# A change to a kernel

A Trainium2 kernel in raw Bass. Each change is traced through the code before it is run; then its result is given, and at the end why.

## The inputs

From the reference program:

~~~python
D_MODEL = 1024
BATCH = 1
SEQ = 256
DEPTH = 2
DEC_BATCH = 8
DEC_SEQ = 8
PAST_LEN = 2048
PAGE_SIZE = 128
N_A_LAYERS = DEPTH // 2
N_B_LAYERS = DEPTH - N_A_LAYERS
SSM_EXPAND = 2
D_INNER = SSM_EXPAND * D_MODEL
SSM_HEAD_DIM = 64
SSM_HEADS = D_INNER // SSM_HEAD_DIM
SSM_GROUPS = 8
SSM_HEADS_PER_GROUP = SSM_HEADS // SSM_GROUPS
D_STATE = 128
CONV_W = 4
CONV_DIM = D_INNER + 2 * SSM_GROUPS * D_STATE
IN_PROJ_DIM = D_INNER + CONV_DIM + SSM_HEADS
SSD_CHUNK = 128
HEAD_DIM = 64
DIL_PATTERNS = ((128, 1), (512, 4), (2048, 16))
N_DIL = len(DIL_PATTERNS)
HEADS_PER_BRANCH = D_MODEL // (2 * HEAD_DIM)
KV_PER_BRANCH = 2
Q_PER_KV = HEADS_PER_BRANCH // KV_PER_BRANCH
N_Q_HEADS = N_DIL * HEADS_PER_BRANCH
N_KV_HEADS = N_DIL * KV_PER_BRANCH
ATTN_OUT_DIM = HEADS_PER_BRANCH * HEAD_DIM
WIN_MAX = max(w for w, _ in DIL_PATTERNS)
WIN_BUF = min(WIN_MAX, PAST_LEN)
ROPE_DIM = HEAD_DIM // 4
ROPE_THETA = 500000.0
Q_BLOCK = 128
PEER_HEADS = 8
PEER_N_KEYS = 128
~~~

The reference program's inputs, by name, type and shape:

~~~text
x_prompt: float32 [1, 256, 1024]
x_sample: float32 [8, 8, 1024]
state_conv: float32 [1, 8, 3, 4096]
state_ssm: float32 [1, 8, 32, 64, 128]
cache_k: float32 [8, 2048, 6, 64]
cache_v: float32 [8, 2048, 6, 64]
p_prompt: float32 [2, 1, 256, 256]
p_sample: float32 [2, 8, 8, 256]
norm_mix: float32 [2, 1024]
norm_ffn: float32 [2, 1024]
norm_ple: float32 [2, 1024]
ssm_w_in: float32 [1, 1024, 6176]
ssm_conv_w: float32 [1, 4, 4096]
ssm_conv_b: float32 [1, 4096]
ssm_dt_bias: float32 [1, 32]
ssm_a_log: float32 [1, 32]
ssm_d: float32 [1, 32]
ssm_norm: float32 [1, 2048]
ssm_w_out: float32 [1, 2048, 1024]
kv_norm: float32 [1024]
w_kv: float32 [1024, 768]
k_norm: float32 [64]
w_q: float32 [1, 1024, 1536]
q_norm: float32 [1, 64]
w_o: float32 [1, 512, 1024]
peer_w_query: float32 [2, 1024, 2048]
peer_sub_keys: float32 [2, 2, 128, 128]
peer_u: float32 [2, 16384, 1024]
peer_v: float32 [2, 16384, 1024]
ple_w_proj: float32 [2, 256, 1024]
ple_w_gate: float32 [2, 1024, 1024]
~~~

## The kernel

This version passes the check below. Parts that the changes do not touch are left out, as marked.

~~~python
import numpy as np
import concourse.bass as bass
import concourse.mybir as mybir
from concourse.alu_op_type import AluOpType as ALU
from contextlib import ExitStack
ACT = mybir.ActivationFunctionType
AX = mybir.AxisListType
F32 = mybir.dt.float32
U32 = mybir.dt.uint32
I32 = mybir.dt.int32
D = 1024
KD = D // 128
NTOK = 320
ROWS = (128, 128, 64)
OFF = (0, 128, 256)
GROUP_TILES = {"P": (0, 1), "S": (2,)}
ALL = (0, 1, 2)
DEC_B, DEC_T, PAST = 8, 8, 2048
D_INNER, CONV_DIM, HEADS, GROUPS, HG, HP, NS = 2048, 4096, 32, 8, 4, 64, 128
XS_BLKS, CONV_BLKS = D_INNER // 128, CONV_DIM // 128
DT_COL = D_INNER + CONV_DIM
PK, PH, TOPK, EXPERTS = 128, 8, 16, 16384
# ... lines 23 to 27 left out
NW = 4
ARENA = 31744
C_ID, C_TRI, C_STRICT, C_TRIS, C_STRICTS, C_ONES, C_BM, C_ID2, C_IOTA, C_END = 0, 128, 256, 384, 448, 512, 640, 648, 712, 728
# ... lines 31 to 81 left out
    def mark(self, key=None, by=1):
        self.n += by
        if key is not None:
            self.counts[key] = self.n
        return self.sem, by
    def at(self, key):
        return self.sem, self.counts[key]
# ... lines 89 to 94 left out
def build(nc, I, O, counts):
# ... lines 96 to 98 left out
    with ctx:
        sb = lambda name, shape, dt=F32: ctx.enter_context(nc.sbuf_tensor(name, shape, dt))
# ... lines 101 to 107 left out
        cst = sb("cst", [128, C_END])
        h = sb("h", [128, 3, D])
        u = sb("u", [128, 3, D])
        uT = sb("uT", [128, 16, NTOK])
        wring = sb("wring", [128, NW, 2048])
# ... lines 113 to 139 left out
        def full(key):
            return bank_full[jobs[key][0]].sem, 1
        def full_at(key):
            b, n = jobs.get(key, (0, 1))
            return bank_full[b].sem, n
        def filled(eng, key):
            eng.wait_ge(*full_at(key))
            return banks[:, jobs.get(key, (0, 1))[0], :]
        def free(key):
            return bank_free[jobs.get(key, (0, 1))[0]].sem, 1
        def freed(key):
            b, n = jobs.get(key, (0, 1))
            return bank_free[b].sem, n
        def advance(steps, n=None):
            for _ in steps if n is None else range(n):
                if n is not None:
                    next(steps, None)
        loads = []
        load_index = {}
        def plan_weight(key, matrix, row0, col0, cols, rows=512):
            load_index[key] = len(loads)
            loads.append((matrix[row0:row0 + rows, col0:col0 + cols].rearrange("(k p) n -> p k n", p=128), rows // 128, cols))
        def plan_project(key, matrix, kchunks, cols):
            for n in range(cols // 512):
                for half in range(kchunks // 4):
                    plan_weight((key, n, half), matrix, half * 512, n * 512, 512)
        plan_project("z", I["w_in"], KD, D_INNER)
        for n in range(CONV_DIM // 512):
# ... lines 168 to 179 stand in the diff
                for half in range(2):
# ... lines 181 to 185 left out
        def slot_view(i):
            _, k, cols = loads[i]
            return wring[:, i % NW, 0:k * cols].rearrange("p (k n) -> p k n", k=k)
        def weight(pe, key, user):
            i = load_index[key]
            last_user[i] = user
            pe.wait_ge(w_ready[i % NW].sem, 16 * (i // NW + 1))
            return slot_view(i)
        load_sent = [0]
        def load_weights(sp, upto):
            while load_sent[0] < upto:
                i = load_sent[0]
                if i >= NW:
                    sp.wait_ge(*full_at(last_user[i - NW]))
                sp.dma_start(slot_view(i), loads[i][0]).then_inc(*w_ready[i % NW].mark(by=16))
                load_sent[0] += 1
# ... lines 202 to 207 left out
        ex = small[:, 680:968].rearrange("p (t g) -> p t g", t=3)
        ec = small[:, 968:1096].rearrange("p (k b) -> p k b", k=16)
# ... lines 210 to 216 stand in the diff
        xc = area(T0 + 1392, 8, NTOK)
# ... lines 218 to 229 left out
        hT = area(T0 + 3072, 8, 256)
        yt = area(T0 + 5120, 2, 256)
        ctm = area(T0 + 5632, 2, 8, 64)
        bm = area(T0 + 6656, 8, 128)
        hfin = area(T0 + 7680, 2, 256)
# ... lines 235 to 243 stand in the diff
        LEAD = 6
        COLS = 32
        BATCH = 16
        HPT = (8, 8, 4)
# ... lines 248 to 273 left out
        rotary = area(8256, 4, 30, 8)
# ... lines 275 to 281 stand in the diff
        sgate = area(10816, 512)
# ... lines 283 to 289 left out
        def chain_steps(t):
# ... lines 291 to 297 stand in the diff
        top_i = arena[:, SEL + 1088:SEL + 1152].bitcast(U32).rearrange("p (a b) -> p a b", a=4)
# ... lines 299 to 314 left out
        sk_raw = area(SEL + 5376, 2, 128)
        skT = area(SEL + 5632, 2, 128)
# ... lines 317 to 341 left out
        PLE_SLOT, KV_SLOT, MIX_SLOT, FFN_SLOT = 0, 1, 0, 1
# ... lines 343 to 350 left out
        hnew_out = [signal(f"state_stored{i}") for i in range(2)]
        hfin_out = [signal(f"final_state_stored{i}") for i in range(2)]
# ... lines 353 to 355 left out
        sk_in = signal("sub_keys_loaded")
# ... lines 357 to 368 left out
        act_done, dve_done, pool_done = signal("scalar_result"), signal("vector_result"), signal("pool_result")
        def stepper(eng, order):
            def s(ins, sig=None, key=None):
                sig = sig or order
                ins.then_inc(*sig.mark(key))
                eng.wait_ge(sig.sem, sig.n)
            def freeing(ins, key):
                ins.then_inc(*free(key))
                eng.wait_ge(*freed(key))
# ... lines 378 to 384 left out
        def spread(ap, n):
            return ap.unsqueeze(2).to_broadcast([ap.shape[0], ap.shape[1], n])
        def repeat(ap, n):
            return ap.unsqueeze(1).to_broadcast([ap.shape[0], n, ap.shape[1]])
        def heads(ap):
            return ap.rearrange("p (h d) -> p h d", d=64)
        PHASE_LEN = [sum(1 for _ in phase_blocks(ph)) for ph in range(7)]
# ... lines 392 to 397 stand in the diff
            def transposes(key, pieces):
                bank = claim(pe, key)
                for col, src in pieces:
                    r, c = src.shape[0], src.shape[-1]
                    mm = pe.transpose(bank[0:c, col:col + r], src, ident[0:r, 0:r])
                mm.then_inc(*full(key))
# ... lines 404 to 410 left out
            def norm_taken(key, tiles=ALL):
                for t in tiles:
                    for half in range(2):
                        pe.wait_ge(*freed(("uT", key, t, half)))
            def norm_transposes(key, tiles=ALL):
                norm_turns(key, tiles)
                norm_taken(key, tiles)
# ... lines 418 to 428 left out
            def project(key, nblocks, kchunks):
                for n in range(nblocks):
                    project_block(key, n, kchunks)
# ... lines 432 to 464 left out
            for q in range(8):
                for j in range(4):
                    pe.wait_ge(*pool_done.at(("newrow", 4 * q + j)))
                transposes(("newst", q), [(j * 128, newT[:, 4 * q + j, :]) for j in range(4)])
            def sample_turn(g):
                for i in range(2):
# ... lines 471 to 477 stand in the diff
                for i in range(2):
                    for q in range(2):
                        pe.wait_ge(*freed(("h0T", 2 * g + i, q)))
# ... lines 481 to 507 left out
            def scan_back(t, g):
# ... lines 509 to 523 left out
                if t < 2:
                    bank = claim(pe, ("state", t, g))
                    pe.matmul(bank[:, 0:256], btok[:, t, g * 128:(g + 1) * 128], xdtt[:, x, :], start=True, stop=True)\
                      .then_inc(*full(("state", t, g)))
                if GROUPS < step_of(t, g) <= 2 * GROUPS:
                    final_state(step_of(t, g) - 1 - GROUPS)
            def turn_rows(t):
                pe.wait_ge(*dve_done.at(("ynorm", t)))
# ... lines 532 to 537 stand in the diff
            pe.wait_ge(*dve_done.at("da"))
# ... lines 539 to 553 left out
            for n in range(3 * GROUPS):
                if n >= 2 * GROUPS:
                    sample_turn(n - 2 * GROUPS)
                if n + 1 < 3 * GROUPS:
                    scan_front(*divmod(n + 1, GROUPS))
# ... lines 559 to 589 stand in the diff
                yield
            def select(l, t, first=0):
                quads = HPT[t] // 2
# ... lines 593 to 631 left out
            def norm_steps(key, t):
                yield
                yield
                yield
                norm_turns(key, (t,))
                yield
                yield
# ... lines 639 to 818 left out
                yield from norm_steps("ffn1", t)
# ... lines 820 to 827 left out
            def combine(n, at):
# ... lines 829 to 846 left out
                else:
                    for half in range(2):
# ... lines 849 to 858 stand in the diff
                    yield from chain(ph - 2)
# ... lines 860 to 884 stand in the diff
# ... lines 885 to 897 left out
        def _(sp):
            def load_gain(i, name, row, last=None):
                if last is not None:
                    sp.wait_ge(*u_ready.at(last))
                sp.dma_start(gain[:, i, :], row.to_broadcast([128, D])).then_inc(*gain_in[i].mark(name, 16))
# ... lines 903 to 915 left out
# ... lines 916 to 921 stand in the diff
                cols = slice(q * 512, (q + 1) * 512)
# ... lines 923 to 929 stand in the diff
                             hnew[:, blk % 2, :, :]).then_inc(*hnew_out[blk % 2].mark(blk, 16))
# ... lines 931 to 968 stand in the diff
                src = I["p_prompt"][l, 0, OFF[t]:OFF[t] + 128, :] if t < 2 else I["p_sample"][l].rearrange("b s d -> (b s) d")
                if last is not None:
                    sp.wait_ge(*full_at(("pT",) + last))
                sp.dma_start(p_rows[0:ROWS[t], :], src).then_inc(*prow_in.mark((l, t), 16))
            def store_heads(t):
                sp.wait_ge(*dve_done.at(("rope", t)))
                for name, src in (("k", qkn[:, NQH:, :].rearrange("p h d -> p (h d)")), ("v", kvs[:, t, 384:768])):
                    dst = O["prompt_" + name][0, OFF[t]:OFF[t] + 128] if t < 2 else O["sample_" + name].rearrange("b s h d -> (b s) h d")
# ... lines 977 to 990 left out
            for t in range(3):
# ... lines 992 to 998 left out
                if t < 2:
# ... lines 1000 to 1006 stand in the diff
                        sp.wait_ge(*full_at((f"wq{t}", n, t)))
# ... lines 1008 to 1010 left out
                    sp.wait_ge(*full_at(("oT", 1)))
# ... lines 1012 to 1044 left out
        def _(act):
            s, freeing = stepper(act, act_order)
            def square(key, t, ready):
                act.wait_ge(*ready)
                s(act.activation(u[0:ROWS[t], t, :], h[0:ROWS[t], t, :], ACT.Square,
                                 accum_out=ssq[0:ROWS[t], t:t + 1]), squares, (key, t))
            def take_turned(key, t):
                for half in range(2):
                    bank = filled(act, ("uT", key, t, half))
                    freeing(act.activation(uT[:, 4 * half:4 * half + 4, OFF[t]:OFF[t] + ROWS[t]],
                                           bank.rearrange("p (j r) -> p j r", j=4)[:, :, 0:ROWS[t]], ACT.Copy),
                            ("uT", key, t, half))
            def norm(key, ready, tiles=ALL):
                act.wait_ge(*dve_done.at("small"))
                for t in tiles:
                    square(key, t, ready(t))
                for t in tiles:
                    take_turned(key, t)
# ... lines 1063 to 1080 left out
            def conv_tanh(b):
                act.wait_ge(*dve_done.at(("conv", b)))
                s(act.activation(sg[:, b % 3, :], cacc[:, b % 3, :], ACT.Tanh, scale=0.5), act_done, ("ctanh", b))
# ... lines 1084 to 1090 stand in the diff
                act.wait_ge(*pool_done.at(("rawstate", b)))
# ... lines 1092 to 1108 left out
            def decay_exp(n):
                (t, g), x = divmod(n, GROUPS), n % 2
                R = ROWS[t]
                if n >= 2:
# ... lines 1113 to 1118 stand in the diff
                R = ROWS[t]
# ... lines 1120 to 1130 left out
                if GROUPS < n <= 2 * GROUPS:
                    gf = n - 1 - GROUPS
                    bank = filled(act, ("hfin", gf))
# ... lines 1134 to 1153 stand in the diff
                s(act.activation(pgate[:, x, 0:n], pgate[:, x, 0:n], ACT.Exp), act_done, ("gate_exp", l, t))
                yield
                yield
            def select(l, t, first=0):
                quads = HPT[t] // 2
# ... lines 1159 to 1189 left out
            def norm_steps(key, t, ready):
                square(key, t, ready)
                for _ in range(4):
                    yield
                take_turned(key, t)
                yield
# ... lines 1196 to 1336 left out
                yield from norm_steps("ffn1", t, dve_done.at(("h", "mix", 1, t)))
# ... lines 1338 to 1350 left out
            def place_batch(n, batch):
# ... lines 1352 to 1355 left out
                elif n > 0:
                    act.wait_ge(*sums_closed.at(UNITS[n - 1]))
# ... lines 1358 to 1381 stand in the diff
                    if kind == "u" and at + 1 == BLOCKS[UNITS[n][1]]:
# ... lines 1383 to 1393 left out
        def _(dve):
            s, freeing = stepper(dve, dve_order)
            def tell(key):
                s(dve.tensor_copy(small[:, 1200:1201], cst[:, 0:1]), dve_done, key)
# ... lines 1398 to 1493 left out
            def turn_rows(t):
                R = ROWS[t]
                dve.wait_ge(*newst_out.at("all"))
                for q in range(4):
                    bank = filled(dve, ("yT", t, q))
# ... lines 1499 to 1557 stand in the diff
                freeing(dve.tensor_tensor(hh, hh, bank[0:ROWS[t], :], ALU.add), (key, n, t))
                if n == 1:
                    tell(("h", "mix", l, t))
# ... lines 1561 to 1579 left out
            def pick_quad(l, t, q):
# ... lines 1581 to 1610 left out
                g = pgate[:, x, ks].rearrange("p (h k) -> p h k", h=2)
# ... lines 1612 to 1617 stand in the diff
                    freeing(dve.tensor_scalar(rowsel[:, x, :], bank[:, 0:128], float(l * EXPERTS), None, ALU.add), ("idx", l, t))
# ... lines 1619 to 1623 left out
            def finish_select(l, t):
# ... lines 1625 to 1672 left out
                    s(dve.tensor_copy(h[0:64, 2, 512:1024], sum_banks[0][64:128, :]), dve_done, ("h", "peer", l, t))
# ... lines 1674 to 1680 stand in the diff
# ... lines 1681 to 1806 left out
            def chain(t):
# ... lines 1808 to 1829 left out
                for n in range(2):
                    add_to_h(f"wo{t}", 1, t, n)
# ... lines 1832 to 1854 stand in the diff
# ... lines 1855 to 1864 left out
        def _(pool):
# ... lines 1866 to 1880 left out
            for n in range(3 * GROUPS):
                t, g = divmod(n, GROUPS)
                R, x = ROWS[t], n % 2
                pool.wait_ge(*freed(("cum", t)))
                pool.wait_ge(*freed(("tok", g // 2, t)))
                if n >= 2:
                    tp, gp = divmod(n - 2, GROUPS)
# ... lines 1888 to 1894 stand in the diff
                s(pool.tensor_tensor(heads(dxs[0:R, x, :]), xg, spread(d_bc[0:R, 4 * g:4 * g + 4], 64), ALU.mult),
                  pool_done, ("dxs", t, g))
                if t == 2:
                    if g >= 2:
                        pool.wait_ge(*full_at(("inter", 2, g - 2)))
# ... lines 1900 to 1902 left out
                    pool.wait_ge(*freed("ec"))
                    for i in range(2):
# ... lines 1905 to 1915 stand in the diff
# ... lines 1916 to 1932 left out
OUTPUTS = [("y_prompt", (1, 256, 1024)), ("y_sample", (8, 8, 1024)), ("prompt_conv", (1, 1, 3, 4096)),
# ... lines 1934 to 1936 left out
def kernel(**inputs):
# ... lines 1938 to 1943 left out
    def program(counts):
        nc = bacc.Bacc("TRN2", target_bir_lowering=False, num_devices=1, dynamic_dma_scratch_size=8192)
        I = {n: nc.dram_tensor(n, a.shape, F32, kind="ExternalInput").ap() for n, a in arrays.items()}
        O = {n: nc.dram_tensor("out_" + n, shape, F32, kind="ExternalOutput").ap() for n, shape in OUTPUTS}
# ... lines 1948 to 1953 left out
~~~

## The check

Each version is built for the chip and then run in the instruction-level simulator with its race detector on. The run must end, and the outputs must be finite and agree with the reference within bounds. A version can fail by a data race, a semaphore race, a deadlock, NaN or inf, wrong values, a read of memory that it has not written, or a refusal by the build. The simulator fills memory that was never written with NaN and refuses most reads of bytes that still belong to an earlier tile. The race detector takes semaphore waits and drains, with what follows from them, as order. Queue order serves between TensorE's matmuls and transposes, except in the row-tile case below; on another engine it does not order a compute instruction's write after an earlier compute instruction's read, whatever the distance. It also counts as data races, when nothing orders them, two engines on one PSUM bank and 32-partition quadrant, reads included; two matmuls from different row tiles of one tiling mode into one bank and quadrant; and two Pool instructions in which different Q7 cores both read or both write the same 16 partitions, the cores being counted from each operand's start partition. A wait on an engine's compute instruction covers its earlier compute instructions. Most reads of SBUF or PSUM bytes last written under another tensor's name are refused, padding included.

## Change 1, to the kernel above

~~~diff
--- before.py
+++ after.py
@@ -168,12 +168,14 @@
             for half in range(2):
                 plan_weight(("xbc", n, half), I["w_in"], half * 512, D_INNER + n * 512, 512)
         plan_project("out", I["w_out"], 16, D)
+        plan_project("query0", I["peer_w_query"][0], KD, PH * 256)
+        plan_project("outS", I["w_out"], 16, D)
+        plan_project("queryS", I["peer_w_query"][0], KD, PH * 256)
         def plan_ple(t):
             for n in range(2):
                 plan_weight((f"pproj0{t}", n, 0), I["ple_w_proj"][0], 0, n * 512, 512, rows=256)
                 for half in range(2):
                     plan_weight((f"pgate0{t}", n, half), I["ple_w_gate"][0], half * 512, n * 512, 512)
-        plan_project("query0", I["peer_w_query"][0], KD, PH * 256)
         for t in ALL:
             plan_ple(t)
             for n, cols in ((0, 512), (1, 256)):
@@ -210,7 +212,7 @@
         ngT = small[:, 1096:1112]
         z = area(0, 3, D_INNER)
         bcT = area(6144, 16, NTOK)
-        xs = area(11264, 3, D_INNER)
+        xs = [area(11264, D_INNER), area(11264 + D_INNER, D_INNER), area(29440, D_INNER)]
         btok = area(17408, 3, 1024)
         T0 = 20480
         raw = area(T0, 4, 347)
@@ -235,9 +237,9 @@
         dxs = area(T0 + 8192, 2, 256)
         cbm = area(T0 + 8704, 2, 128)
         assert T0 + 8960 <= ARENA
-        h0 = u[:, :, :].rearrange("p s (b n) -> p s b n", b=8)
-        h0T = wring[:, 2, :].rearrange("p (s b n) -> p s b n", s=2, b=8)
-        hnew = wring[:, 3, :].rearrange("p (s b n) -> p s b n", s=2, b=8)
+        h0 = [v.rearrange("p (b n) -> p b n", b=8) for v in (u[:, 2, :], btok[:, 0, :], btok[:, 1, :])]
+        h0T = bcT[:, :, 0:128].rearrange("p (s b) n -> p s b n", s=2)
+        hnew = hT.rearrange("p g n -> p (g n)").rearrange("p (s b n) -> p s b n", s=2, b=8)
         UNITS = ((0, 0), (0, 1), (0, 2), (1, 0), (1, 1), (1, 2))
         BLOCKS = (128, 128, 64)
         PSLOTS = 14
@@ -275,7 +277,8 @@
         sm = area(6720, 2, 768)
         pt = area(8256, 2, 6, 128)
         osb = area(9792, 512)
-        qT = area(0, 16, NTOK)
+        qT = area(0, 16, 256)
+        qTS = area(4096, 16, 64)
         qT1 = area(6720, 16, 128)
         pT = area(10304, 2, 128)
         p_rows = area(10560, PLE)
@@ -291,7 +294,8 @@
             return 5 + 6 + 5 + 6 + 14 + (14, 21, 38)[t] + 2 + 3 + 5 + (29, 29, 23)[t]
         def select_steps(t, first=0):
             return 5 * (HPT[t] // 2 - first) + 2 + (2 if first == 0 else 0)
-        SIDE_STEPS = (select_steps(0, 1) + select_steps(1), select_steps(2), chain_steps(0), chain_steps(1), chain_steps(2), 11, 11)
+        LATE_STEPS = 9 + 5 + 9
+        SIDE_STEPS = (max(2 + select_steps(1), LATE_STEPS), select_steps(2), chain_steps(0), chain_steps(1), chain_steps(2), 11, 11)
         SEL = 11328
         sc = area(SEL, 2, 4, 128)
         top_v = area(SEL + 1024, 4, 16)
@@ -392,6 +396,11 @@
         def due(ph, i):
             upto = lambda k: SIDE_STEPS[ph] * k // PHASE_LEN[ph]
             return upto(i + 1) - upto(i)
+        def both(a, b):
+            for _ in range(SIDE_STEPS[0]):
+                next(a, None)
+                next(b, None)
+                yield
         block = ctx.enter_context(nc.Block())
         @block.tensor
         def _(pe):
@@ -471,7 +480,7 @@
                     blk = 2 * g + i
                     pe.wait_ge(*h0_in[blk % 3].at(blk))
                     for q in range(2):
-                        transposes(("h0T", blk, q), [(b * 128, h0[:, blk % 3, 4 * q + b, :]) for b in range(4)])
+                        transposes(("h0T", blk, q), [(b * 128, h0[blk % 3][:, 4 * q + b, :]) for b in range(4)])
             def sample_states(g):
                 x = step_of(2, g) % 2
                 pe.wait_ge(*pool_done.at(("ctm", g)))
@@ -532,6 +541,50 @@
                 for q in range(4):
                     transposes(("yT", t, q), [(j * 128, z[0:ROWS[t], t, (4 * q + j) * 128:(4 * q + j + 1) * 128])
                                               for j in range(4)])
+            def turn_sub_keys(l):
+                pe.wait_ge(*sk_in.at(l))
+                transposes(("sk", l), [(c * 128, sk_raw[:, c, :]) for c in range(2)])
+            def scores(l, t, quads):
+                for q in quads:
+                    bank = claim(pe, ("score", l, t, q))
+                    if t < 2:
+                        for j in range(4):
+                            src = qT[:, 4 * q + j, OFF[t]:OFF[t] + 128] if l == 0 else qT1[:, 4 * q + j, :]
+                            mm = pe.matmul(bank[:, j * 128:(j + 1) * 128], src, skT[:, j % 2, :], start=True, stop=True)
+                    else:
+                        for hf in range(2):
+                            for j in range(4):
+                                src = qTS[:, 8 * hf + 4 * q + j, :] if l == 0 else qT1[:, 8 * hf + 4 * q + j, 0:64]
+                                mm = pe.matmul(bank[64 * hf:64 * hf + 64, j * 128:(j + 1) * 128], src, skT[:, j % 2, :],
+                                               start=True, stop=True)
+                    mm.then_inc(*full(("score", l, t, q)))
+            def first_queries(n):
+                w = [weight(pe, ("query0", n, half), ("q", 4 * n + 3)) for half in range(2)]
+                for j in range(4):
+                    bank = claim(pe, ("q", 4 * n + j))
+                    for k in range(KD):
+                        mm = pe.matmul(bank[:, 0:256], w[k // 4][:, k % 4, j * 128:(j + 1) * 128], uT[:, k, 0:256],
+                                       start=(k == 0), stop=(k == KD - 1))
+                    mm.then_inc(*full(("q", 4 * n + j)))
+            def first_scores(q):
+                for b in range(4 * q, 4 * q + 4):
+                    pe.wait_ge(*freed(("q", b)))
+                scores(0, 0, [q])
+            def after_sample_turn(g):
+                if g == 0:
+                    turn_sub_keys(0)
+                    for t in range(2):
+                        for q in range(4):
+                            pe.wait_ge(*freed(("yT", t, q)))
+                if g < 2:
+                    project_block("out", g, 16, (0, 1))
+                if g == 2:
+                    pe.wait_ge(*freed(("sk", 0)))
+                    norm_transposes("ffn0", (0, 1))
+                if 2 <= g < 6:
+                    first_queries(g - 2)
+                if 3 <= g < 7:
+                    first_scores(g - 3)
             for q in range(6):
                 for t in range(3):
                     pe.wait_ge(*freed(("tok", q, t)))
@@ -559,31 +612,12 @@
                 scan_back(*divmod(n, GROUPS))
                 if n % GROUPS == 0 and n > 0:
                     turn_rows(n // GROUPS - 1)
+                if n >= 2 * GROUPS:
+                    after_sample_turn(n - 2 * GROUPS)
             turn_rows(2)
-            for t in range(3):
-                for q in range(4):
-                    pe.wait_ge(*freed(("yT", t, q)))
-            project("out", 2, 16)
-            def scores(l, t, quads):
-                for q in quads:
-                    bank = claim(pe, ("score", l, t, q))
-                    if t < 2:
-                        for j in range(4):
-                            src = qT[:, 4 * q + j, OFF[t]:OFF[t] + 128] if l == 0 else qT1[:, 4 * q + j, :]
-                            mm = pe.matmul(bank[:, j * 128:(j + 1) * 128], src, skT[:, j % 2, :], start=True, stop=True)
-                    else:
-                        for hf in range(2):
-                            for j in range(4):
-                                src = qT[:, 8 * hf + 4 * q + j, 256:320] if l == 0 else qT1[:, 8 * hf + 4 * q + j, 0:64]
-                                mm = pe.matmul(bank[64 * hf:64 * hf + 64, j * 128:(j + 1) * 128], src, skT[:, j % 2, :],
-                                               start=True, stop=True)
-                    mm.then_inc(*full(("score", l, t, q)))
             def turn_indices(l, t):
                 pe.wait_ge(*dve_done.at(("expert", l, t, HPT[t] // 2 - 1)))
                 transposes(("idx", l, t), [(0, pick1[:, 0:HPT[t] * TOPK])])
-            def turn_sub_keys(l):
-                pe.wait_ge(*sk_in.at(l))
-                transposes(("sk", l), [(c * 128, sk_raw[:, c, :]) for c in range(2)])
             def finish_select(l, t):
                 turn_indices(l, t)
                 yield
@@ -849,10 +883,34 @@
                         mm = pe.matmul(sum_banks[0][64 * half:64 * half + 64, :], ident[0:64, 0:64],
                                        h[0:64, 2, half * 512:(half + 1) * 512], start=False, stop=True, skip_group_check=True)
                 mm.then_inc(*sums_closed.mark((l, t)))
+            def late():
+                for q in range(4):
+                    pe.wait_ge(*freed(("yT", 2, q)))
+                for n in range(2):
+                    for half in range(4):
+                        project_half("outS", n, half, 2, 16)
+                        yield
+                yield
+                yield from norm_steps("ffn0", 2)
+                norm_taken("ffn0", (2,))
+                for i in range(8):
+                    for b in (2 * i, 2 * i + 1):
+                        w = [weight(pe, ("queryS", b // 4, half), ("qS", b | 3)) for half in range(2)]
+                        bank = claim(pe, ("qS", b))
+                        for k in range(KD):
+                            mm = pe.matmul(bank[:, 0:64], w[k // 4][:, k % 4, (b % 4) * 128:(b % 4 + 1) * 128],
+                                           uT[:, k, 256:320], start=(k == 0), stop=(k == KD - 1))
+                        mm.then_inc(*full(("qS", b)))
+                    yield
+                yield
+                for b in range(16):
+                    pe.wait_ge(*freed(("qS", b)))
+            def first_select():
+                yield from finish_select(0, 0)
+                yield from select(0, 1)
             def beside(ph):
                 if ph == 0:
-                    yield from select(0, 0, 1)
-                    yield from select(0, 1)
+                    yield from both(late(), first_select())
                 elif ph == 1:
                     yield from select(0, 2)
                 elif ph < 5:
@@ -860,25 +918,6 @@
                 else:
                     yield from embed(1, ph - 5)
             open_bank = [None]
-            turn_sub_keys(0)
-            norm_transposes("ffn0")
-            for n in range(4):
-                w = [weight(pe, ("query0", n, half), ("q", 4 * n + 3)) for half in range(2)]
-                for j in range(4):
-                    bank = claim(pe, ("q", 4 * n + j))
-                    for k in range(KD):
-                        mm = pe.matmul(bank[:, 0:NTOK], w[k // 4][:, k % 4, j * 128:(j + 1) * 128], uT[:, k, :],
-                                       start=(k == 0), stop=(k == KD - 1))
-                    mm.then_inc(*full(("q", 4 * n + j)))
-                if n == 0:
-                    pe.wait_ge(*freed(("sk", 0)))
-                else:
-                    for b in range(4 * n - 4, 4 * n):
-                        pe.wait_ge(*freed(("q", b)))
-                    if n < 3:
-                        scores(0, 0, [n - 1])
-            for b in range(12, 16):
-                pe.wait_ge(*freed(("q", b)))
             for b in (6, 7):
                 pe.wait_ge(bank_free[b].sem, bank_uses[b])
             ring[0] = 6
@@ -916,6 +955,8 @@
             sp.dma_start(a_bc, I["ssm_a_log"].to_broadcast([128, 32])).then_inc(vec_in.sem, 16)
             sp.dma_start(dtb_bc, I["ssm_dt_bias"].to_broadcast([128, 32])).then_inc(vec_in.sem, 16)
             sp.dma_start(d_bc, I["ssm_d"].to_broadcast([128, 32])).then_inc(vec_in.sem, 16)
+            sp.dma_start(sk_raw, I["peer_sub_keys"][0].rearrange("c k d -> k c d")).then_inc(*sk_in.mark(0, 16))
+            load_gain(FFN_SLOT, "ffn0", I["norm_ffn"][0:1, :])
             load_weights(sp, load_index[("out", 0, 0)])
             for q in range(8):
                 sp.wait_ge(*freed(("newst", q)))
@@ -923,7 +964,7 @@
                 sp.dma_start(O["prompt_conv"][0, 0, :, cols], newst[0:3, q, :]).then_inc(*newst_out.mark(by=16))
                 sp.dma_start(O["sample_conv"][0, :, :, cols].rearrange("b w c -> (b w) c"), newst[3:27, q, :])\
                   .then_inc(*newst_out.mark("all", 16))
-            load_weights(sp, load_index[("out", 0, 0)] + 2)
+            load_weights(sp, load_index[("out", 1, 0)])
             def store_state(blk):
                 sp.wait_ge(*dve_done.at(("hnew", blk)))
                 sp.dma_start(O["sample_ssm"][0, :, 2 * blk:2 * blk + 2, :, :].rearrange("b h p n -> (h p) b n"),
@@ -931,38 +972,41 @@
             for t in range(3):
                 for half in range(2):
                     sp.wait_ge(*full_at(("uT", "mix0", t, half)))
-            for blk in range(16):
+            def load_state(blk):
                 if blk >= 3:
                     sp.wait_ge(*dve_done.at(("hnew", blk - 3)))
-                sp.dma_start(h0[:, blk % 3, :, :],
+                sp.dma_start(h0[blk % 3],
                              I["state_ssm"][0, :, 2 * blk:2 * blk + 2, :, :].rearrange("b h p n -> (h p) b n"))\
                   .then_inc(*h0_in[blk % 3].mark(blk, 16))
-                if blk == 2:
-                    for g in range(8):
-                        sp.wait_ge(*freed(("hfin", g)))
-                        sp.dma_start(O["prompt_ssm"][0, 0, 4 * g:4 * g + 4, :, :].rearrange("(i h) p n -> (h p) i n", i=2),
-                                     hfin[:, g % 2, :].rearrange("p (i n) -> p i n", i=2)).then_inc(*hfin_out[g % 2].mark(g, 16))
-                if blk >= 3:
-                    store_state(blk - 3)
-            for blk in (13, 14, 15):
-                store_state(blk)
-            for blk in (14, 15):
-                sp.wait_ge(*hnew_out[blk % 2].at(blk))
-            load_weights(sp, load_index[("query0", 0, 0)])
+            def store_final(g):
+                sp.wait_ge(*freed(("hfin", g)))
+                sp.dma_start(O["prompt_ssm"][0, 0, 4 * g:4 * g + 4, :, :].rearrange("(i h) p n -> (h p) i n", i=2),
+                             hfin[:, g % 2, :].rearrange("p (i n) -> p i n", i=2)).then_inc(*hfin_out[g % 2].mark(g, 16))
+            load_state(0)
+            for g in range(6):
+                store_final(g)
+            sp.wait_ge(*full_at(("state", 1, 7)))
+            load_state(1)
+            load_state(2)
+            for g in (6, 7):
+                store_final(g)
+            for g in range(8):
+                for blk in (2 * g, 2 * g + 1):
+                    if blk + 3 < 16:
+                        load_state(blk + 3)
+                    store_state(blk)
+                if g < 6:
+                    load_weights(sp, load_index[("out", 0, 0)] + (8, 10, 14, 16, 18, 20)[g])
             def store_tokens(t):
                 sp.wait_ge(*dve_done.at(("ple", 1, 1, t)))
                 dst = O["y_prompt"][0, OFF[t]:OFF[t] + 128, :] if t < 2 else O["y_sample"].rearrange("b s d -> (b s) d")
                 sp.dma_start(dst, h[0:ROWS[t], t, :]).then_inc(stored.sem, 16)
             sp.wait_ge(*freed(("yT", 2, 3)))
-            sp.dma_start(sk_raw, I["peer_sub_keys"][0].rearrange("c k d -> k c d")).then_inc(*sk_in.mark(0, 16))
-            load_gain(FFN_SLOT, "ffn0", I["norm_ffn"][0:1, :])
-            load_weights(sp, load_index[("query0", 1, 0)])
             sp.dma_start(gq, I["q_norm"].to_broadcast([128, 64])).then_inc(qk_gain_in.sem, 16)
             sp.dma_start(gk, I["k_norm"].rearrange("(a d) -> a d", a=1).to_broadcast([128, 64])).then_inc(qk_gain_in.sem, 16)
-            load_weights(sp, load_index[("query0", 3, 0)])
-            for t in range(3):
-                for n in range(2):
-                    sp.wait_ge(*full_at(("out", n, t)))
+            load_weights(sp, load_index[("queryS", 0, 0)])
+            for n in range(2):
+                sp.wait_ge(*full_at(("outS", n, 2)))
             sp.dma_start(masks[:, 0:768], I["masks"][:, 384:1152]).then_inc(*masks_in.mark("P", 16))
             sp.dma_start(masks[:, 768:1152], I["masks"][:, 0:384]).then_inc(*masks_in.mark("P", 16))
             def load_ple_rows(l, t, last=None):
@@ -1000,7 +1044,6 @@
                     load_gain(FFN_SLOT, f"ffn1{t}", I["norm_ffn"][1:2, :], ("kv", t))
                 load_weights(sp, load_index[(f"wo{t}", 0, 0)])
                 if t == 0:
-                    sp.wait_ge(*full_at(("sk", 0)))
                     sp.dma_start(sk_raw, I["peer_sub_keys"][1].rearrange("c k d -> k c d")).then_inc(*sk_in.mark(1, 16))
                 if t == 2:
                     for n in range(3):
@@ -1084,7 +1127,7 @@
             def take_tokens(n):
                 for t in range(3):
                     bank = filled(act, ("tok", n, t))
-                    dst = xs[0:ROWS[t], t, n * 512:(n + 1) * 512] if n < 4 else btok[0:ROWS[t], t, (n - 4) * 512:(n - 3) * 512]
+                    dst = xs[t][0:ROWS[t], n * 512:(n + 1) * 512] if n < 4 else btok[0:ROWS[t], t, (n - 4) * 512:(n - 3) * 512]
                     freeing(act.activation(dst, bank[0:ROWS[t], :], ACT.Copy), ("tok", n, t))
             for b in range(CONV_BLKS):
                 bank = filled(act, ("xbc", b))
@@ -1113,6 +1156,32 @@
                     act.wait_ge(*full_at(("y", (n - 2) // 8, (n - 2) % 8)))
                 bank = filled(act, ("seg", t, g))
                 freeing(act.activation(dec[0:R, x, 0:4 * R], bank[0:R, 0:4 * R], ACT.Exp), ("seg", t, g))
+            def take_score(l, t, q):
+                bank = filled(act, ("score", l, t, q))
+                if q >= 2:
+                    act.wait_ge(*dve_done.at(("gate_in", l, t, q - 2)))
+                elif (l, t) != (0, 0):
+                    l0, t0 = UNITS[3 * l + t - 1]
+                    act.wait_ge(*dve_done.at(("gate_in", l0, t0, HPT[t0] // 2 - 1)))
+                freeing(act.activation(sc[:, q % 2, :, :], bank.rearrange("p (j r) -> p j r", j=4), ACT.Copy), ("score", l, t, q))
+            def take_sub_keys(l):
+                bank = filled(act, ("sk", l))
+                freeing(act.activation(skT, bank[:, 0:256].rearrange("p (c k) -> p c k", c=2), ACT.Copy), ("sk", l))
+            def after_sample_turn(g):
+                if g == 0:
+                    take_sub_keys(0)
+                if g == 1:
+                    for t in range(2):
+                        square("ffn0", t, dve_done.at(("h", "mix", 0, t)))
+                if g == 2:
+                    for t in range(2):
+                        take_turned("ffn0", t)
+                if 2 <= g < 6:
+                    for b in range(4 * g - 8, 4 * g - 4):
+                        bank = filled(act, ("q", b))
+                        freeing(act.activation(qT[:, b, :], bank[:, 0:256], ACT.Copy), ("q", b))
+                if 3 <= g < 7:
+                    take_score(0, 0, g - 3)
             decay_exp(0)
             for n in range(3 * GROUPS):
                 (t, g), x = divmod(n, GROUPS), n % 2
@@ -1134,20 +1203,11 @@
                     if gf >= 2:
                         act.wait_ge(*hfin_out[gf % 2].at(gf - 2))
                     freeing(act.activation(hfin[:, gf % 2, :], bank[:, 0:256], ACT.Copy), ("hfin", gf))
+                if t == 2:
+                    after_sample_turn(g)
                 act.wait_ge(*dve_done.at(("gated", t, g)))
                 s(act.activation(yt[0:R, x, :], z[0:R, t, g * 256:(g + 1) * 256], ACT.Square,
                                  accum_out=gvar[0:R, t, g:g + 1]), act_done, ("gsq", t, g))
-            def take_score(l, t, q):
-                bank = filled(act, ("score", l, t, q))
-                if q >= 2:
-                    act.wait_ge(*dve_done.at(("gate_in", l, t, q - 2)))
-                elif (l, t) != (0, 0):
-                    l0, t0 = UNITS[3 * l + t - 1]
-                    act.wait_ge(*dve_done.at(("gate_in", l0, t0, HPT[t0] // 2 - 1)))
-                freeing(act.activation(sc[:, q % 2, :, :], bank.rearrange("p (j r) -> p j r", j=4), ACT.Copy), ("score", l, t, q))
-            def take_sub_keys(l):
-                bank = filled(act, ("sk", l))
-                freeing(act.activation(skT, bank[:, 0:256].rearrange("p (c k) -> p c k", c=2), ACT.Copy), ("sk", l))
             def finish_select(l, t):
                 x, n = (3 * l + t) % 2, HPT[t] * TOPK
                 act.wait_ge(*dve_done.at(("gate_in", l, t, HPT[t] // 2 - 1)))
@@ -1358,24 +1418,28 @@
                 else:
                     act.wait_ge(*dve_done.at("place_zero"))
                 s(act.activation(place_spots(t, batch), batch_tokens(t, batch), ACT.Copy), act_done, ("placed", n, batch))
+            def late():
+                for _ in range(9):
+                    yield
+                yield from norm_steps("ffn0", 2, dve_done.at(("h", "mix", 0, 2)))
+                for i in range(9):
+                    for b in (2 * i - 2, 2 * i - 1):
+                        if b >= 0:
+                            bank = filled(act, ("qS", b))
+                            freeing(act.activation(qTS[:, b, :], bank[:, 0:64], ACT.Copy), ("qS", b))
+                    yield
+            def first_select():
+                yield from finish_select(0, 0)
+                yield from select(0, 1)
             def beside(ph):
                 if ph == 0:
-                    yield from select(0, 0, 1)
-                    yield from select(0, 1)
+                    yield from both(late(), first_select())
                 elif ph == 1:
                     yield from select(0, 2)
                 elif ph < 5:
                     yield from chain(ph - 2)
                 else:
                     yield from embed(1, ph - 5)
-            take_sub_keys(0)
-            norm("ffn0", lambda t: dve_done.at(("h", "mix", 0, t)))
-            for n in range(5):
-                for b in range(4 * n, 4 * n + 4 if n < 4 else 16):
-                    bank = filled(act, ("q", b))
-                    freeing(act.activation(qT[:, b, :], bank[:, 0:NTOK], ACT.Copy), ("q", b))
-                if 1 <= n < 3:
-                    take_score(0, 0, n - 1)
             for ph in range(7):
                 side = beside(ph)
                 for i, (kind, n, at) in enumerate(phase_blocks(ph)):
@@ -1499,59 +1563,6 @@
                     freeing(dve.tensor_tensor(uT[:, 4 * q:4 * q + 4, OFF[t]:OFF[t] + R],
                                               bank.rearrange("p (j r) -> p j r", j=4)[:, :, 0:R],
                                               spread(ngT[:, 4 * q:4 * q + 4], R), ALU.mult), ("yT", t, q))
-            decays(0)
-            decays(1)
-            mix(0)
-            for n in range(3 * GROUPS):
-                t, g = divmod(n, GROUPS)
-                R, x = ROWS[t], n % 2
-                if n + 2 < 3 * GROUPS:
-                    decays(n + 2)
-                if n + 1 < 3 * GROUPS:
-                    mix(n + 1)
-                if t == 2:
-                    if g >= 1:
-                        dve.wait_ge(*full_at(("hupd", 2 * g - 1, 1)))
-                    s(dve.tensor_tensor(bm[0:64, :, :], repeat(btok[0:64, 2, g * 128:(g + 1) * 128], 8),
-                                        spread(cst[0:64, C_BM:C_BM + 8], 128), ALU.mult), dve_done, ("bm", g))
-                    for i in range(2):
-                        blk = 2 * g + i
-                        dve.wait_ge(*pool_done.at(("h0s", blk)))
-                        if blk >= 2:
-                            dve.wait_ge(*hnew_out[blk % 2].at(blk - 2))
-                        for q in range(2):
-                            bank = filled(dve, ("hupd", blk, q))
-                            freeing(dve.tensor_tensor(hnew[:, i, 4 * q:4 * q + 4, :], h0[:, blk % 3, 4 * q:4 * q + 4, :],
-                                                      bank.rearrange("p (b n) -> p b n", b=4), ALU.add), ("hupd", blk, q))
-                        tell(("hnew", blk))
-                y = yt[0:R, x, :]
-                if n >= 2:
-                    dve.wait_ge(*act_done.at(("gsq", (n - 2) // 8, (n - 2) % 8)))
-                dve.wait_ge(*pool_done.at(("dxs", t, g)))
-                if t == 0:
-                    bank = filled(dve, ("y", t, g))
-                    freeing(dve.tensor_tensor(y, bank[0:R, 0:256], dxs[0:R, x, :], ALU.add), ("y", t, g))
-                else:
-                    bank = filled(dve, ("inter", t, g))
-                    freeing(dve.tensor_tensor(heads(y), heads(bank[0:R, 0:256]), spread(ex[0:R, t, 4 * g:4 * g + 4], 64),
-                                              ALU.mult), ("inter", t, g))
-                    s(dve.tensor_tensor(y, y, dxs[0:R, x, :], ALU.add))
-                    bank = filled(dve, ("y", t, g))
-                    freeing(dve.tensor_tensor(y, y, bank[0:R, 0:256], ALU.add), ("y", t, g))
-                zz = z[0:R, t, g * 256:(g + 1) * 256]
-                s(dve.tensor_tensor(zz, zz, y, ALU.mult), dve_done, ("gated", t, g))
-                if t == 0:
-                    bank = filled(dve, ("state", t, g))
-                    freeing(dve.tensor_copy(hT[:, g, :], bank[:, 0:256]), ("state", t, g))
-                if t == 1:
-                    s(dve.tensor_tensor(heads(hT[:, g, :]), heads(hT[:, g, :]), spread(ex[:, t, 64 + 4 * g:68 + 4 * g], 64), ALU.mult))
-                    bank = filled(dve, ("state", t, g))
-                    freeing(dve.tensor_tensor(hT[:, g, :], hT[:, g, :], bank[:, 0:256], ALU.add), ("state", t, g))
-                if g == GROUPS - 1:
-                    scale_rows(t)
-                if g == 0 and t > 0:
-                    turn_rows(t - 1)
-            turn_rows(2)
             def add_to_h(key, l, t, n):
                 hh = h[0:ROWS[t], t, n * 512:(n + 1) * 512]
                 bank = filled(dve, (key, n, t))
@@ -1612,6 +1623,72 @@
                 s(dve.tensor_tensor(g, best_v, best_v[:, :, 0:1].to_broadcast([128, 2, TOPK]), ALU.subtract),
                   dve_done, ("gate_in", l, t, q))
                 yield
+            def after_sample_turn(g):
+                if g < 2:
+                    for t in range(2):
+                        add_to_h("out", 0, t, g)
+                if g == 1:
+                    norm("ffn0", FFN_SLOT, (0, 1))
+                if g >= 4:
+                    advance(pick_quad(0, 0, g - 4))
+            decays(0)
+            decays(1)
+            mix(0)
+            for n in range(3 * GROUPS):
+                t, g = divmod(n, GROUPS)
+                R, x = ROWS[t], n % 2
+                if n + 2 < 3 * GROUPS:
+                    decays(n + 2)
+                if n + 1 < 3 * GROUPS:
+                    mix(n + 1)
+                if t == 2:
+                    if g >= 1:
+                        dve.wait_ge(*full_at(("hupd", 2 * g - 1, 1)))
+                    s(dve.tensor_tensor(bm[0:64, :, :], repeat(btok[0:64, 2, g * 128:(g + 1) * 128], 8),
+                                        spread(cst[0:64, C_BM:C_BM + 8], 128), ALU.mult), dve_done, ("bm", g))
+                    for i in range(2):
+                        blk = 2 * g + i
+                        dve.wait_ge(*pool_done.at(("h0s", blk)))
+                        if blk == 0:
+                            dve.wait_ge(*full_at(("hfin", 7)))
+                        if blk >= 2:
+                            dve.wait_ge(*hnew_out[blk % 2].at(blk - 2))
+                        for q in range(2):
+                            bank = filled(dve, ("hupd", blk, q))
+                            freeing(dve.tensor_tensor(hnew[:, i, 4 * q:4 * q + 4, :], h0[blk % 3][:, 4 * q:4 * q + 4, :],
+                                                      bank.rearrange("p (b n) -> p b n", b=4), ALU.add), ("hupd", blk, q))
+                        tell(("hnew", blk))
+                y = yt[0:R, x, :]
+                if n >= 2:
+                    dve.wait_ge(*act_done.at(("gsq", (n - 2) // 8, (n - 2) % 8)))
+                dve.wait_ge(*pool_done.at(("dxs", t, g)))
+                if t == 0:
+                    bank = filled(dve, ("y", t, g))
+                    freeing(dve.tensor_tensor(y, bank[0:R, 0:256], dxs[0:R, x, :], ALU.add), ("y", t, g))
+                else:
+                    bank = filled(dve, ("inter", t, g))
+                    freeing(dve.tensor_tensor(heads(y), heads(bank[0:R, 0:256]), spread(ex[0:R, t, 4 * g:4 * g + 4], 64),
+                                              ALU.mult), ("inter", t, g))
+                    s(dve.tensor_tensor(y, y, dxs[0:R, x, :], ALU.add))
+                    bank = filled(dve, ("y", t, g))
+                    freeing(dve.tensor_tensor(y, y, bank[0:R, 0:256], ALU.add), ("y", t, g))
+                zz = z[0:R, t, g * 256:(g + 1) * 256]
+                s(dve.tensor_tensor(zz, zz, y, ALU.mult), dve_done, ("gated", t, g))
+                if t == 0:
+                    bank = filled(dve, ("state", t, g))
+                    freeing(dve.tensor_copy(hT[:, g, :], bank[:, 0:256]), ("state", t, g))
+                if t == 1:
+                    s(dve.tensor_tensor(heads(hT[:, g, :]), heads(hT[:, g, :]), spread(ex[:, t, 64 + 4 * g:68 + 4 * g], 64), ALU.mult))
+                    bank = filled(dve, ("state", t, g))
+                    freeing(dve.tensor_tensor(hT[:, g, :], hT[:, g, :], bank[:, 0:256], ALU.add), ("state", t, g))
+                if g == GROUPS - 1:
+                    scale_rows(t)
+                if g == 0 and t > 0:
+                    turn_rows(t - 1)
+                if t == 2:
+                    after_sample_turn(g)
+            turn_rows(2)
+            tell("scan_over")
             def take_indices(l, t):
                 bank, x = filled(dve, ("idx", l, t)), (3 * l + t) % 3
                 if t < 2:
@@ -1674,7 +1751,7 @@
             def norm_steps(key, i, t, name):
                 yield
                 norm(key, i, (t,), name)
-                if (key, t) == ("ffn1", 2):
+                if t == 2 and key in ("ffn0", "ffn1"):
                     s(dve.tensor_copy(u[64:128, 2, :], u[0:64, 2, :]))
                 for _ in range(4):
                     yield
@@ -1832,23 +1909,28 @@
                     yield
                 yield from norm_steps("ffn1", FFN_SLOT, t, f"ffn1{t}")
                 yield from ask(t)
+            def late():
+                for n in range(2):
+                    for _ in range(4):
+                        yield
+                    add_to_h("outS", 0, 2, n)
+                yield
+                yield from norm_steps("ffn0", FFN_SLOT, 2, "ffn0")
+                for _ in range(9):
+                    yield
+            def first_select():
+                yield from finish_select(0, 0)
+                yield from select(0, 1)
             def beside(ph):
                 if ph == 0:
-                    yield from select(0, 0, 1)
-                    yield from select(0, 1)
+                    yield from both(late(), first_select())
                 elif ph == 1:
                     yield from select(0, 2)
                 elif ph < 5:
                     yield from chain(ph - 2)
                 else:
                     yield from embed(1, ph - 5)
-            for n in range(2):
-                for t in range(3):
-                    add_to_h("out", 0, t, n)
-            norm("ffn0", FFN_SLOT)
-            s(dve.tensor_copy(u[64:128, 2, :], u[0:64, 2, :]))
             s(dve.memset(place, 0.0), dve_done, "place_zero")
-            advance(pick_quad(0, 0, 0))
             for ph in range(7):
                 side = beside(ph)
                 for i, (kind, n, at) in enumerate(phase_blocks(ph)):
@@ -1888,7 +1970,7 @@
                     pool.wait_ge(*full_at(("y", tp, gp)))
                     pool.wait_ge(*full_at(("state", tp, gp) if tp < 2 else ("hupd", 2 * gp + 1, 1)))
                     pool.wait_ge(*dve_done.at(("gated", tp, gp)))
-                xg = heads(xs[0:R, t, g * 256:(g + 1) * 256])
+                xg = heads(xs[t][0:R, g * 256:(g + 1) * 256])
                 s(pool.tensor_tensor(heads(xdt[0:R, x, :]), xg, spread(dt[0:R, t, 4 * g:4 * g + 4], 64), ALU.mult))
                 s(pool.tensor_tensor(heads(xdtt[0:R, x, :]), heads(xdt[0:R, x, :]),
                                      spread(ex[0:R, t, 32 + 4 * g:36 + 4 * g], 64), ALU.mult), pool_done, ("xdt", t, g))
@@ -1905,11 +1987,14 @@
                         blk = 2 * g + i
                         for q in range(2):
                             pool.wait_ge(*full_at(("h0T", blk, q)))
-                        hh = h0[:, blk % 3, :, :]
+                        hh = h0[blk % 3]
                         s(pool.tensor_tensor(hh, hh, spread(ec[:, blk, :], 128), ALU.mult), pool_done, ("h0s", blk))
             tables = {which: I["peer_" + which].rearrange("l e d -> (l e) d") for which in "uv"}
             for g in (6, 7):
                 pool.wait_ge(*hfin_out[g % 2].at(g))
+            for blk in (14, 15):
+                pool.wait_ge(*hnew_out[blk % 2].at(blk))
+            pool.wait_ge(*dve_done.at("scan_over"))
             for ph in range(7):
                 for kind, n, at in phase_blocks(ph):
                     (l, t), (k, use) = UNITS[n], turn_of[kind, n, at]
~~~

### Trace

1. Hunks in order.
- Weight plan: the `query0` line moves ahead of the `plan_ple` definition; `outS` and `queryS` are added, 8 loads each.
- `xs` becomes three areas, tile 2 at 29440.
- `h0` slots become `u[:,2]`, `btok[:,0]`, `btok[:,1]`; `h0T` goes to `bcT` columns 0:128; `hnew` goes over `hT`.
- `qT` shrinks to 16x256; `qTS` is 4096..5120.
- `SIDE_STEPS[0]`, `LATE_STEPS`, `both`.
- PE: scores for tile 0, queries and `out` for tiles 0, 1 inside the sample scan; tile 2's `outS` and queries in `late()`.
- SP: `sk_raw` and the ffn0 gain load early; states, finals and weights are reordered.
- ACT and DVE: matching `after_sample_turn` and `late`; DVE adds `full_at(("hfin", 7))` and `scan_over`.
- Pool: `xs[t]`, `h0[blk % 3]`, waits on `hnew_out` and `scan_over`.

2. Space. `dxs` and `cbm` end at T0 + 8960 = 29440. `xs[2]` covers 29440..31488, ending 256 words (1 KiB) below ARENA 31744. `h0` needs 8*128 = 1024 words; `u[:,2]` and each `btok` tile have 1024. `hT` is 8*256 = 2048 contiguous words, as is `hnew` 2*8*128. `h0T` splits 16 rows as 2x8 with n = 128.

3. Does the early `sk_raw` DMA hit live bytes? It sits at 11328 + 5376 = 16704..16960 and `skT` ends at 17216. `xs[0]`, `xs[1]` now end at 15360 and `btok` starts at 17408, so the vacated tile 2 area holds both. `sc` at 11328..12352 overlaps `xs[0]`, whose Pool reads precede results that PE and DVE awaited in tile 0, long before the score bank fills. Closed.

4. Are `h0` slots free at load? Slot 0 waits for all `("uT","mix0",t,half)`. Slots 1 and 2 wait for `full_at(("state", 1, 7))`, the last PE read of `btok` tiles 0, 1; `bm` reads tile 2 only. Reuse waits `("hnew", blk - 3)`, and DVE had waited Pool's `h0s`, which had waited PE's transposes. Closed.

5. Does `hnew` overwrite `hT` too early? `final_state(7)` runs when `step_of` = 16, at the end of `scan_back(2,0)`; DVE waits hfin 7 before block 0. Can that lock? Before hfin, PE claims at least four `hupd` banks, `y` and `inter`. None is freed by DVE until hfin fills. With eight banks in the scan ring, hfin's bank belonged to a front job of step 17, freed by `decay_exp(17)` or `mix(17)`, both issued earlier. The exact claim order is left out; the count fits.

6. `hfin` traffic: ACT waits `hfin_out.at(gf - 2)`. SP stores finals 0..5, waits state (1,7), loads blocks 1 and 2, stores 6 and 7. Block 1 is issued before final 7 is awaited, so PE's `sample_turn(0)` can proceed. Closed.

7. `h0T` over `bcT[...,0:128]`: tile 0 columns are read by PE in tile 0 steps; the copy waits on a later PE transpose. Tile 2 uses 256:320. Disjoint.

8. Weight ring, load indices relative to `out`. Initially 0..3. g=0: 4..7 wait on `out` n=0, done by PE after step 16. g=1: 8, 9 wait on `out` n=1. g=2: 10..13 wait on `out` n=1 and query n=0, PE at g=2. g=3: 14, 15 wait on query 1. g=4: 16, 17 wait on query 2. g=5: 18, 19 wait on query 3, PE at g=5. Each wait names PE work of the same g. States for g+1 (block 3 at g=0, 13 at g=5) are issued before that wait. No cycle. The keys that `project_block` records with tiles (0,1) are left out.

9. Norm across engines. DVE at g=1 adds both `out` halves, tells `("h","mix",0,t)`, then needs the squares; ACT at g=1 has already done `decay_exp(18)` and squares after that tell. PE at g=2 transposes and waits on ACT's `take_turned` at g=2, which asks only for those transposes. Closed. Writing `uT` columns 0:256 follows PE's `out` reads.

10. Scores: ACT copies query blocks 4g-8..4g-5 at g=2..5 and score g-3 at g=3..6. At g=5 score 2 waits `gate_in` 0, made by DVE at g=4; at g=6 score 3 waits `gate_in` 1 from g=5. PE's `first_scores(3)` at g=6 waits blocks 12..15, freed at g=5. DVE picks 0..3 at g=4..7. `qT` covers z tiles 0 and 1 exactly, 0..4096; these were transposed before `out`. Closed.

11. Does `late` end within the steps? `select_steps(1)` = 5*4+2+2 = 24, so SIDE_STEPS[0] = max(26, 23) = 26. PE: 8+1+5+8+1 = 23, the final waits on the 24th next. ACT: 9+5+9 = 23. DVE: 9+5+9 = 23. Alignment: PE closes `outS` n=0 at next 4, DVE adds at 5; n=1 at 8, added at 9. ACT squares at 10, DVE norms at 11, PE turns at 13, ACT takes at 14, PE queries from 15, ACT copies from 16. The order is consistent. Whether the phase ring keeps `outS`'s open bank from being reclaimed depends on `project_half` and the claims, not printed.

12. `qTS` 4096..5120 overlays z tile 2; ACT writes after PE matmuls following `turn_rows(2)`. `u[:,2]` is squared after `("h","mix",0,2)`, later in DVE than the last `hnew` (block 15 uses slot 0). DVE then copies `u[64:128, 2]` as before, now under `t == 2`.

13. Removed waits. The `hnew_out` waits on SP protected wring, which is no longer used for it; Pool now waits 14 and 15 before gathering, as well as `scan_over`, which follows DVE's last reads and the PE work behind `yT` (2,3). Dropping SP's `sk` wait is covered by its earlier wait on `outS`, later PE work. The Trainium skill's DMA page says only the full completion count means landed data; each store slot has its own semaphore here, waited at its mark.

14. Could selection scratch written at g>=4 overlie z tile 2 or tile 2 columns of `bcT`? Printed scratch (`sc`, `top_v`, `top_i`, `sk_raw`, `skT`) lies from 11328 up, clear of both. `pgate`, `pick1` and `rowsel` are not printed and give no finding.

15. Forecast: every printed dependency closes. The riskiest new access is `hnew` over `hT`, closed by `dve.wait_ge(*full_at(("hfin", 7)))`. What remains is the unprinted placement and bank-ring detail. A pass is expected.

Verdict before the run: it passes the check (chance of passing: 72 in 100).

### Result

The version passed the check. It also gave the right result on a Trainium2 chip.

## Why change 1 passed

A near version deadlocked:

~~~text
DeadlockException: Deadlock detected!
simulate(): machine quiescent with 6 timeline(s) still parked — deadlock:
  Core 0: DVE waits for PE, PE waits for DVE.
  Core 0: DVE is stuck at I-10319 (TensorTensor, kernel.py:1649): bank_full7 (Sem107) is 22 and must be >= 23. PE I-1244 (Matmult, kernel.py:411) would add 1, but comes 7 instructions after I-1233, where PE is stuck; 14 more instructions would add to it.
  Core 0: PE is stuck at I-1233 (EventSemaphore, just before kernel.py:500): vector_result (Sem182) is 123 and must be >= 124. DVE I-10319 (TensorTensor, kernel.py:1649) would add 1, but DVE is stuck at it; 161 more instructions would add to it.
[cut]
~~~

From that version to this one:

~~~diff
--- before.py
+++ after.py
@@ -1645,6 +1645,4 @@
                     if g >= 1:
                         dve.wait_ge(*full_at(("hupd", 2 * g - 1, 1)))
-                    else:
-                        dve.wait_ge(*full_at(("hfin", 7)))
                     s(dve.tensor_tensor(bm[0:64, :, :], repeat(btok[0:64, 2, g * 128:(g + 1) * 128], 8),
                                         spread(cst[0:64, C_BM:C_BM + 8], 128), ALU.mult), dve_done, ("bm", g))
@@ -1652,4 +1650,6 @@
                         blk = 2 * g + i
                         dve.wait_ge(*pool_done.at(("h0s", blk)))
+                        if blk == 0:
+                            dve.wait_ge(*full_at(("hfin", 7)))
                         if blk >= 2:
                             dve.wait_ge(*hnew_out[blk % 2].at(blk - 2))
~~~

The easiest place to break it was the new home of `hnew` over `hT`. In this code DVE does not write block 0 until PE has turned the last prompt state, and PE issues `final_state(7)` only at the end of step 16, behind its sample work for g = 0. The line that protects `hT` is `if blk == 0:` with `dve.wait_ge(*full_at(("hfin", 7)))`. It stands after the `bm` product and just before the first `hnew` add.

The near version held the same wait in an `else:` ahead of that product. Its message names both sides. DVE is stuck at the TensorTensor that writes `bm`, with bank_full7 at 22 of 23. PE is stuck with vector_result at 123 of 124, and that same TensorTensor would supply the missing 1. PE's Matmult that would raise bank_full7 comes 7 instructions behind the stuck one. That it is the transpose for `("hfin", 7)` follows from the wait that differs.

The rule comes from the code and the message: before it has issued the product, a producer must not wait for work that its consumer issues only after taking the product. With `bm` sent first, PE goes on to `hfin`. The later `hnew` adds need `hfin` full, and PE does not need those adds to get there. PE's own wait on `bm` is in left-out lines.

The trace in hindsight. The forecast was right. Step 5 decided it: it placed `final_state(7)` at `step_of` = 16 and asked whether the DVE wait can lock. It closed on banks alone and never checked that `bm` leaves DVE before the wait, which is the order the near run shows to matter.

Step 9 is false: "DVE at g=1 adds both `out` halves". `add_to_h("out", 0, t, g)` adds half 0 at g = 0 and half 1 at g = 1; the tell still comes at g = 1. Step 8's "Each wait names PE work of the same g" is also loose: at g = 2, loads 10 and 11 wait on `out` n=1, which PE issued at g = 1. Earlier work cannot make a cycle, so its conclusion stands.

Step 5's "eight banks in the scan ring" and its claim order were guesses. Steps 8, 9 and 11 rested partly on left-out lines, and step 14 left `pgate`, `pick1` and `rowsel` open. The pass settles those doubts for the simulator, and the chip run gave the right result.

To carry over. When a new buffer overlay adds a wait on an engine that also produces an operand for the awaited engine, check that the operand is issued before the wait, as well as that the wait precedes the overwrite.
